# A change to a kernel

A Trainium2 kernel in raw Bass. Each change is traced through the code before it is run; then its result is given, and at the end why.

## The inputs

From the reference program:

~~~python
D_MODEL = 2048
BATCH = 1
SEQ = 256
DEPTH = 1
GRID_W = 64
CTX_LEN = 256
F_WIDTH = D_MODEL // 2
F_GROUPS = 4
F_GW = F_WIDTH // F_GROUPS
M_HEADS = 8
M_WIDTH = D_MODEL // 2
M_DV = M_WIDTH // M_HEADS
M_DK = M_DV // 2
QK_WIDTH = 2 * M_HEADS * M_DK
N_GATES = 4 * M_HEADS
PROJ_WIDTH = F_WIDTH + QK_WIDTH + M_WIDTH + M_WIDTH + N_GATES
MIX_WIDTH = F_WIDTH + M_WIDTH
CHUNK = 64
CONV_K = 3
N_KEYS = 128
N_EXPERTS = N_KEYS * N_KEYS
PEER_HEADS = 8
PEER_TOPK = 16
PEER_QDIM = 256
PEER_BLOCK = 128
N_MOD = 6
EPS = 1e-6
kernel_name = 'hybrid_fnet_mlstm_peer_dit'
_drawn_inputs = setup_inputs
def setup_inputs(seed: int = 0) -> dict:
    key = jax.random.key(seed)
    ks = jax.random.split(key, 20)
    nrm = lambda k, shape, s: jax.random.normal(k, shape, jnp.float32) * s
    L, D = DEPTH, D_MODEL
    f_bias = jnp.linspace(3.0, 6.0, M_HEADS, dtype=jnp.float32)
    i_bias = jnp.zeros((M_HEADS,), jnp.float32)
    gate_base = jnp.concatenate([i_bias, f_bias, i_bias, f_bias])
    return {
        'x': nrm(ks[0], (BATCH, SEQ, D), 1.0),
        'c': nrm(ks[1], (BATCH, D), 1.0),
        'ctx': nrm(ks[2], (BATCH, CTX_LEN, D), 1.0),
        'c_ctx': nrm(ks[3], (D,), 1.0),
        'w_mod': nrm(ks[4], (L, D, N_MOD * D), 0.5 * D ** -0.5),
        'b_mod': nrm(ks[5], (L, N_MOD * D), 0.02),
        'g_norm_mix': 1.0 + nrm(ks[6], (L, D), 0.02),
        'g_norm_ffn': 1.0 + nrm(ks[7], (L, D), 0.02),
        'w_in': nrm(ks[8], (L, D, PROJ_WIDTH), D ** -0.5),
        'b_gate': gate_base + nrm(ks[9], (L, N_GATES), 0.1),
        'conv_qk': nrm(ks[10], (L, CONV_K, CONV_K, QK_WIDTH), 1.0 / CONV_K),
        'g_fourier': 1.0 + nrm(ks[11], (L, F_WIDTH), 0.02),
        'g_mlstm': 1.0 + nrm(ks[12], (L, M_WIDTH), 0.02),
        'w_out': nrm(ks[13], (L, MIX_WIDTH, D), MIX_WIDTH ** -0.5),
        'w_query': nrm(ks[14], (L, D, PEER_HEADS * PEER_QDIM), D ** -0.5),
        'sub_keys': nrm(ks[15], (L, PEER_HEADS, 2, N_KEYS, PEER_QDIM // 2), (PEER_QDIM // 2) ** -0.5),
        'expert_u': nrm(ks[16], (L, N_EXPERTS, D), D ** -0.5),
        'expert_v': nrm(ks[17], (L, N_EXPERTS, D), 1.0),
        'g_final': 1.0 + nrm(ks[18], (D,), 0.02),
    }
def setup_inputs(seed=0):
    import zlib
    import numpy as np
    out = dict(_drawn_inputs(seed))
    spreads = {}
    factors = {'g_norm_mix': 3.939,
     'g_fourier': 46.945,
     'g_mlstm': 74.277,
     'g_final': 23.292,
     'g_norm_ffn': 12.7}
    for name, (base, spread) in spreads.items():
        noise = np.random.default_rng([zlib.crc32(name.encode()), seed]).standard_normal(out[name].shape)
        drawn = base * np.exp(spread * noise) if base else spread * noise
        out[name] = __import__('jax').numpy.asarray(drawn.astype(out[name].dtype))
    for name, factor in factors.items():
        out[name] = (out[name] * factor).astype(out[name].dtype)
    return out
~~~

## The kernel

This version passes the check below. Parts that the changes do not touch are left out, as marked.

~~~python
from contextlib import ExitStack
import numpy as np
import concourse.bass as bass
from concourse import mybir
from concourse.alu_op_type import AluOpType as ALU
F32 = mybir.dt.float32
U32 = mybir.dt.uint32
ACT = mybir.ActivationFunctionType
AX_X = mybir.AxisListType.X
P = 128
D = 2048
KB = D // P
T = 256
TB = T // P
GRID_W = 64
ROWS = T // GRID_W
CH = 512
KH = KB // 2
FW = D // 2
FG = 4
GW = FW // FG
MH = 8
DV = 128
DK = 64
EPS = 1e-6
PH = 8
NK = 128
TOPK = 16
FAR = -1e30
LOWEST = -3e38
FN_BANKS = ((5, 6), (0, 1))
REDUCE_BEHIND = [4, 6, 10, 15, 19, 22, 24, 26, 28, 31]
J0 = 4
SPREAD_ORDER = (0, 2, 1, 3)
RANKS = TB * PH * TOPK
BLOCK_RANKS = PH * TOPK
EARLY = 5
LEAD = 20
LAG = 4
U_SLOTS, V_SLOTS = 6, 7
Y_BLOCKS = [*range(KB // 2, KB), *range(KB // 2)]
Y_BANKS = (0, 1, 3, 4)
PICK_STEPS = 24
C_ID = 0
C_DFT = C_ID + P
C_MASK = C_DFT + 2 * CH
C_IOTA = C_MASK + 2 * P
C_ONE = C_IOTA + 16
C_EPS = C_ONE + 32
C_ZERO = C_EPS + 1
C_SEL = C_ZERO + P
C_ALL = C_SEL + 15
V_C = 0
V_B = 32
V_G = 64
V_CONV = 80
V_ALL = V_CONV + 72
W_IN_CHUNKS = [3, 2, 4, 5, 0, 1, 6, 7]
GATE_ROWS = [0, 64, 32, 96]
NG = 104
MODB = 16
MODB_EARLY, MODB_LATE = 2, 12
def u_slot(r):
    return r % EARLY if r < LEAD else (r - LEAD) % U_SLOTS
U_BEFORE = [max((p for p in range(r) if u_slot(p) == u_slot(r)), default=None) for r in range(RANKS)]
U_LOADS = [sum(u_slot(p) == u_slot(r) for p in range(r + 1)) for r in range(RANKS)]
def constants():
    c = np.zeros((P, C_ALL), np.float32)
    c[:, C_ID:C_ID + P] = np.eye(P)
    for b in range(2):
        a = 2 * np.pi * ((np.outer(b * P + np.arange(P), np.arange(T))) % T) / T
        c[:, C_DFT + b * CH:C_DFT + b * CH + T] = np.cos(a)
        c[:, C_DFT + b * CH + T:C_DFT + (b + 1) * CH] = np.sin(a)
    s, j = np.meshgrid(np.arange(P), np.arange(P), indexing="ij")
# ... lines 75 to 82 left out
def build(nc, x, c, ctx, c_ctx, w_mod, b_mod, g_norm_mix, g_norm_ffn, w_in, b_gate, conv_qk,
          g_fourier, g_mlstm, w_out, w_query, sub_keys, expert_u, expert_v, g_final, consts, out):
    with ExitStack() as stack:
        def sb(name, shape, dt=F32):
            return stack.enter_context(nc.sbuf_tensor(name, shape, dt))
        def sem(name):
            return stack.enter_context(nc.semaphore(name))
        ps = stack.enter_context(nc.psum_tensor("ps", [P, 8, CH], F32))
        ring = sb("ring", [P, 8, D])
        A = sb("A", [P, TB, D])
        B = sb("B", [P, TB, D])
        H = sb("H", [P, KB, CH])
        KT = sb("KT", [P, 4, 2 * T])
        QT = sb("QT", [P, 4, T])
        VX = sb("VX", [P, 4, MH, DV + 1])
        modrow = sb("modrow", [P, D])
        gy = sb("gy", [P, D])
        K = sb("K", [P, C_ALL])
# ... lines 101 to 103 left out
        vec = sb("vec", [P, V_ALL])
        shT = sb("shT", [P, 2, KB])
        gT = sb("gT", [P, 2, KB])
        gsb = sb("gsb", [NG, 2 * T])
        t1 = sb("t1", [40, 2 * T])
# ... lines 109 to 112 left out
        st = sb("st", [P, 64])
        small = sb("small", [P, 16])
        ident = K[:, C_ID:C_ID + P]
        ones32 = K[:, C_ONE:C_ONE + 32]
        eps = K[:, C_EPS:C_EPS + 1]
        zeros = K[:, C_ZERO:C_ZERO + P]
        dft = K[:, C_DFT:C_DFT + 2 * CH].rearrange("p (b n) -> p b n", b=2)
        flat = lambda t: t[:].rearrange("p a b -> p (a b)")
        ringf, Hf, KTf, QTf = flat(ring), flat(H), flat(KT), flat(QT)
        VXf = VX[:].rearrange("p a b c -> p (a b c)")
        W = [ringf[:, i * KH * CH:(i + 1) * KH * CH].rearrange("p (k n) -> p k n", k=KH)
             for i in range(4)]
        rows = flat(acc)[0:32, 0:3 * P]
        moda = VXf[:, 0:2 * D]
        add4 = K[:, C_SEL:C_SEL + 2]
        vecz = flat(acc)[:, CH:2 * CH].rearrange("p (k j) -> p k j", k=KB)
        gate_cols = KTf[:, 0:KB * 4 * MH].rearrange("p (k n) -> p k n", k=KB)
        conv_rows = QTf[0:9, 0:2 * CH]
        kraw = B[:, 0, :].rearrange("p (j t) -> p j t", j=4)
        qraw = B[:, 1, 0:4 * T].rearrange("p (j t) -> p j t", j=4)
        wexp = B[:, 0, :].rearrange("p (d s j) -> p d s j", d=2, s=4)
        hm = B[:, 1, :].rearrange("p (b n) -> p b n", b=2)
        pts = Hf[:, 6144:8192].rearrange("p (r b n) -> p r b n", r=2, b=2)
        tmp = ringf[:, 0:4 * D]
        yT = Hf[:, 0:4096].rearrange("p (k t) -> p k t", k=KB)
        ga1, sh2 = Hf[:, 4096:6144], Hf[:, 6144:8192]
# ... lines 139 to 147 left out
        siu, pos, half = (QTf[:, a:z].bitcast(U32) for a, z in ((768, 800), (800, 816), (816, 832)))
        halff, sv, si = QTf[:, 832:848], QTf[:, 848:880], QTf[:, 880:912]
        top, sel, eflt = QTf[:, 912:928], QTf[:, 928:960], QTf[:, 960:976]
        topd, dots, wgt, act_t, soft = (VXf[:, D + 256 * i:D + 256 * (i + 1)] for i in range(5))
        sums = VXf[:, D + 1280:D + 1296]
        eidx = flat(acc)[:, 0:256].bitcast(U32)
        u_rows = [*(ring[:, 4 + i, :] for i in range(4)), VXf[:, 0:D],
                  qh[:].rearrange("p a b t -> p (a b t)")]
        v_rows = [*(ring[:, i, :] for i in range(4)), Hf[:, 0:D], Hf[:, D:2 * D], modrow[:]]
        wgf = flat(wg)
        diag = wgf[:, 0:4 * P].rearrange("p (s n) -> p s n", s=4)
        mod_dram = nc.dram_tensor("mod_rows", (4, D), F32, kind="Internal").ap()
        names = """ym_ready wg_ready picked pick_step ld_const ld_c ld_rows ld_x ld_ctx ld_wg ld_bg ld_gy ld_bm
        ld_x2 ld_gffn st_mod ld_ga1 ld_sc2 ld_sh2 ld_ga2 ld_keys ld_gfin wg_zero silu_c vec_psum vec_ready vecz_zero vecz_ready moda_free
        modcol_psum mod_ready ssq std rstd xn_ready xT_psum ht_act w_free m_free modb_red
        modb_free proj_free gates_psum abs_ready ln_ready thr_in thr_ready u_ready uT_psum
        uT_ready kconv qconv k_ready q_ready ones_v fn1_done fn1_free fn2_done fn2_free s_done
        diag_in exp_done p_done num_done num_free y_ready yT_psum yT_ready
        g2_ready o_sig hsq out_free x1_ready ssq2 std2 h2_ready h2T_psum h2T_ready keys_psum
        keys_ready q_free score_psum score_ready u_free pair_free
        diag_ready exp_ready soft_ready bank_done ssq3 std3 final_ready stored dve act""".split()
        S = {n: sem(n) for n in names}
        w_ld = [sem(f"w_ld{i}") for i in range(2)]
        m_ld = [sem(f"m_ld{i}") for i in range(2)]
        a_ld = [sem(f"a_ld{i}") for i in range(4)]
        u_ld = [sem(f"u_ld{i}") for i in range(U_SLOTS)]
        v_ld = [sem(f"v_ld{i}") for i in range(V_SLOTS)]
        def chain(engine, name):
            count = [0]
            def link(ins):
                count[0] += 1
                ins.then_inc(S[name], 1)
                engine.wait_ge(S[name], count[0])
            return link
        def dve_chain(engine):
            def steps(n):
                count = [0]
                def step(ins):
                    count[0] += 1
                    assert count[0] <= PICK_STEPS
                    ins.then_inc(S["pick_step"], 1)
                    engine.wait_ge(S["pick_step"], n * PICK_STEPS + count[0])
                return step
            return steps
        block = stack.enter_context(nc.Block())
        @block.sync
        def _(sp):
            sp.dma_start(K[:], consts).then_inc(S["ld_const"], 16)
            def load(piece, src, kh, n0):
                sp.dma_start(W[piece % 2], src[kh * KH * P:(kh + 1) * KH * P, n0].rearrange(
                    "(k p) n -> p k n", p=P)).then_inc(w_ld[piece % 2], 16)
            wm, wi = w_mod[0], w_in[0]
            def load_moda(n):
                for kh in range(2):
                    piece = 2 * n + kh
                    if piece >= 4:
                        sp.wait_ge(S["w_free"], piece - 3)
                    sp.dma_start(W[piece % 4], wm[kh * KH * P:(kh + 1) * KH * P, n * CH:(n + 1) * CH
                                                  ].rearrange("(k p) n -> p k n", p=P)
                                 ).then_inc(a_ld[piece % 4], 16)
            sp.wait_ge(S["ld_c"], 32)
            sp.wait_ge(S["ld_rows"], 48)
            load_moda(0)
            blocks = [(B, ctx, "ld_ctx", 0), (B, ctx, "ld_ctx", 1), (A, x, "ld_x", 0), (A, x, "ld_x", 1)]
            for n, (tile, src, loaded, b) in enumerate(blocks, 1):
                load_moda(n)
                sp.dma_start(tile[:, b, :], src[0, b * P:(b + 1) * P, :]).then_inc(S[loaded], 16)
            for n in range(5, 8):
                load_moda(n)
            for i, n in enumerate(W_IN_CHUNKS):
                for kh in range(2):
                    sp.wait_ge(S["w_free"], 16 + 2 * i + kh - 1 if i else 13 + kh)
                    load(kh, wi, kh, bass.ds(n * CH, CH))
            sp.wait_ge(S["y_ready"], 1)
            for base, src in ((32, w_out[0]), (40, w_query[0])):
                with sp.Fori(0, 4) as n:
                    for kh in range(2):
                        sp.wait_ge(S["w_free"], n * 2 + (base + kh - 1))
                        load(kh, src, kh, bass.ds(n * CH, CH))
            for b in range(TB):
                for n in range(4):
                    sp.wait_ge(S["final_ready"], 4 * b + n + 1)
                    part = slice(n * CH, (n + 1) * CH)
                    sp.dma_start(out[0, b * P:(b + 1) * P, part], B[:, b, part]
                                 ).then_inc(S["stored"], 16)
            sp.wait_ge(S["stored"], 16 * 4 * TB)
        @block.gpsimd
        def _(pool):
            nc.gpsimd.memset(wg[:], 0.0).then_inc(S["wg_zero"], 1)
            nc.gpsimd.memset(bg[:], 0.0).then_inc(S["wg_zero"], 1)
            pool.wait_ge(S["wg_zero"], 2)
            pool.wait_ge(S["w_free"], 2)
            gates0 = 8 * CH
            pool.dma_start(gate_cols, w_in[0][:, gates0:gates0 + 4 * MH].rearrange(
                "(k p) n -> p k n", p=P)).then_inc(S["ld_wg"], 16)
            for g, r in enumerate(GATE_ROWS):
                pool.dma_start(bg[r:r + MH, :], b_gate[0:1, g * MH:(g + 1) * MH].rearrange(
                    "a n -> n a")).then_inc(S["ld_bg"], 16)
            for r in range(4):
                pool.dma_start(modrow[32 * r:32 * r + 1, :], b_mod[0:1, (2 + r) * D:(3 + r) * D]
                               ).then_inc(S["ld_bm"], 16)
            pool.wait_ge(S["ld_wg"], 16)
            for g, r in enumerate(GATE_ROWS):
                nc.gpsimd.tensor_copy(wg[:, :, r:r + MH], gate_cols[:, :, g * MH:(g + 1) * MH]
                                      ).then_inc(S["wg_ready"], 1)
            pool.wait_ge(S["w_free"], 16)
            wm = w_mod[0]
            def load(m, kh):
                pool.dma_start(W[2 + kh], wm[kh * KH * P:(kh + 1) * KH * P,
                                             bass.ds(m * CH + 2 * D, CH)].rearrange(
                    "(k p) n -> p k n", p=P)).then_inc(m_ld[kh], 16)
            for kh in range(2):
                load(0, kh)
            def load_from(m0, m1):
                with pool.Fori(m0, m1) as m:
                    for kh in range(2):
                        pool.wait_ge(S["m_free"], m * 2 + (kh - 1))
                        load(m, kh)
            load_from(1, MODB_LATE + 1)
            pool.dma_start(gy[:, 0:FW], g_fourier.to_broadcast([P, FW])).then_inc(S["ld_gy"], 16)
            pool.dma_start(gy[:, FW:D], g_mlstm.to_broadcast([P, FW])).then_inc(S["ld_gy"], 16)
            def spread(r, dst, loaded):
                pool.dma_start(mod_dram[r:r + 1, :], modrow[32 * r:32 * r + 1, :]
                               ).then_inc(S["st_mod"], 16)
                pool.wait_ge(S["st_mod"], 16 * (SPREAD_ORDER.index(r) + 1))
                pool.dma_start(dst, mod_dram[r:r + 1, :].to_broadcast([P, D])
                               ).then_inc(S[loaded], 16)
            pool.wait_ge(S["modb_free"], MODB_LATE)
            pool.wait_ge(S["w_free"], 32)
            spread(0, ga1, "ld_ga1")
            pool.wait_ge(S["num_done"], 4 * MH)
# ... lines 279 to 293 left out
            def gather(table, rows_, rank, loaded):
                nc.gpsimd.indirect_dma_start(
                    rows_, None, table,
                    bass.IndirectOffsetOnAxis(ap=eidx[:, rank:rank + 1], axis=0)
                ).then_inc(loaded, 16)
            def gather_u(r):
                if r % TOPK == 0:
                    pool.wait_ge(S["picked"], r // TOPK + 1)
                if U_BEFORE[r] is not None:
                    pool.wait_ge(S["u_free"], U_BEFORE[r] + 1)
                gather(expert_u[0], u_rows[u_slot(r)], r, u_ld[u_slot(r)])
            def gather_v(r):
                if r >= V_SLOTS:
                    pool.wait_ge(S["pair_free"], r - V_SLOTS + 1)
                gather(expert_v[0], v_rows[r % V_SLOTS], r, v_ld[r % V_SLOTS])
            pool.wait_ge(S["h2_ready"], 2 * TB)
            for r in range(LEAD):
                gather_u(r)
            pool.wait_ge(S["w_free"], 48)
            pool.wait_ge(S["score_psum"], 8)
            for i in range(LEAD - LAG):
# ... lines 315 to 323 left out
        def _(act):
            link = chain(act, "act")
            nc_a = nc.scalar
            def fnet_out(g):
                act.wait_ge(S["fn2_done"], g + 1)
                for b in range(TB):
                    src = ps[:, (2, 7)[g % 2], b * T:(b + 1) * T]
                    nc_a.copy(A[:, b, g * GW:(g + 1) * GW], src)
                    nc_a.activation(tmp[:, (g * 2 + b) * GW:(g * 2 + b + 1) * GW], src, ACT.Square,
                                    accum_out=st[:, 8 + b * FG + g:9 + b * FG + g]
                                    ).then_inc(S["fn2_free"], 1)
            act.dma_start(rows[0:KB, 0:P], c[0].rearrange("(k p) -> k p", p=P)).then_inc(S["ld_c"], 16)
            act.dma_start(rows[KB:2 * KB, 0:P], c_ctx.rearrange("(k p) -> k p", p=P)
                          ).then_inc(S["ld_c"], 16)
            act.dma_start(rows[0:32, P:2 * P], b_mod[0, 0:2 * D].rearrange("(k p) -> k p", p=P)
                          ).then_inc(S["ld_rows"], 16)
            act.dma_start(rows[0:KB, 2 * P:3 * P], g_norm_mix[0].rearrange("(k p) -> k p", p=P)
                          ).then_inc(S["ld_rows"], 16)
            act.dma_start(conv_rows, conv_qk[0].rearrange("a b n -> (a b) n")
                          ).then_inc(S["ld_rows"], 16)
            act.wait_ge(S["ld_c"], 32)
            nc_a.activation(rows[:, 0:P], rows[:, 0:P], ACT.Silu).then_inc(S["silu_c"], 1)
            act.wait_ge(S["ld_const"], 16)
            for i, (tile, loaded) in enumerate(((B, "ld_ctx"), (A, "ld_x"))):
                act.wait_ge(S[loaded], 32)
                for b in range(TB):
                    o = (2 * i + b) * D
                    nc_a.activation(Hf[:, o:o + D], tile[:, b, :], ACT.Square,
                                    accum_out=st[:, 2 * i + b:2 * i + b + 1]).then_inc(S["ssq"], 1)
            act.wait_ge(S["ssq"], 4)
            nc_a.activation(st[:, 4:8], st[:, 0:4], ACT.Sqrt, bias=eps, scale=1.0 / D
                            ).then_inc(S["std"], 1)
            act.wait_ge(S["mod_ready"], 1)
            for k in range(KB):
                act.wait_ge(S["xT_psum"], k + 1)
                for side, c_ in ((0, 1), (1, 0)):
                    cols = slice(side * T, (side + 1) * T)
                    ins = nc_a.activation(H[:, k, cols], ps[:, k % 6, cols], ACT.Identity,
                                          bias=shT[:, c_, k:k + 1], scale=gT[:, c_, k:k + 1])
                ins.then_inc(S["ht_act"], 1)
            act.wait_ge(S["ld_bg"], 64)
            act.wait_ge(S["gates_psum"], 1)
            nc_a.activation(gsb[:], ps[0:NG, 0, :], ACT.Identity, bias=bg[:]
                            ).then_inc(S["proj_free"], 1)
            group = 1
            for i, n in enumerate(W_IN_CHUNKS[:4]):
                act.wait_ge(S["w_free"], 16 + 2 * (i + 1))
                for j in range(4):
                    bank = ps[:, group % 7, :]
                    if n == 3:
                        dst, src = kraw[:, j, :], bank
                    elif n == 2:
# ... lines 376 to 382 left out
                if n == 2:
                    act.wait_ge(S["abs_ready"], 1)
                    link(nc_a.activation(t2[:], t2[:], ACT.Exp, scale=-1.0))
                    nc_a.activation(t2[:], t2[:], ACT.Ln, bias=K[0:40, C_ONE:C_ONE + 1]
                                    ).then_inc(S["ln_ready"], 1)
            for b in range(4):
# ... lines 389 to 401 left out
            for h in range(MH):
                if h % 2 == 1:
                    i = 4 + h // 2
                    n = W_IN_CHUNKS[i]
                    act.wait_ge(S["w_free"], 16 + 2 * (i + 1))
                    col = n * CH if n < 2 else FW + (n - 6) * CH
                    for b in range(TB):
# ... lines 409 to 437 left out
            nc_a.activation(st[:, 40:56], st[:, 16:32], ACT.Sqrt, bias=eps, scale=1.0 / DV
                            ).then_inc(S["std"], 1)
            fnet_out(FG - 1)
            act.wait_ge(S["fn2_free"], 2 * FG)
            nc_a.activation(st[:, 32:40], st[:, 8:16], ACT.Sqrt, bias=eps, scale=1.0 / GW
                            ).then_inc(S["std"], 1)
            for i, k in enumerate(Y_BLOCKS):
                act.wait_ge(S["yT_psum"], i + 1)
# ... lines 446 to 457 left out
            link(ins)
            nc_a.activation(st[:, 2:4], st[:, 0:2], ACT.Sqrt, bias=eps).then_inc(S["std2"], 1)
            act.wait_ge(S["st_mod"], 16 * 4)
            for i in range(4):
# ... lines 462 to 467 left out
            def soft_of(g):
                act.wait_ge(S["picked"], g + 1)
                nc_a.activation(soft[:, g * TOPK:(g + 1) * TOPK], topd[:, g * TOPK:(g + 1) * TOPK],
                                ACT.Exp, accum_out=sums[:, g:g + 1]).then_inc(S["exp_ready"], 1)
            for n in range(4):
                act.wait_ge(S["w_free"], 40 + 2 * (n + 1))
                for i in range(2):
                    nc_a.copy(qh[:, n % 2, 2 * i:2 * i + 2, :],
# ... lines 476 to 485 left out
            def weight_of(r):
                act.wait_ge(S["u_free"], r + 1)
                link(nc_a.activation(act_t[:, r:r + 1], dots[:, r:r + 1], ACT.Gelu_apprx_tanh))
                link(nc_a.activation(wgt[:, r:r + 1], act_t[:, r:r + 1], ACT.Copy,
                                     scale=soft[:, r:r + 1]))
                if r >= 4:
                    act.wait_ge(S["pair_free"], r - 3)
                nc_a.activation(diag[:, r % 4, :], ident, ACT.Copy, scale=wgt[:, r:r + 1]
                                ).then_inc(S["diag_ready"], 1)
            def final_std(b):
                for n in range(4):
                    act.wait_ge(S["ssq3"], 4 * b + n + 1)
                    cols = slice(n * CH, (n + 1) * CH)
                    ins = nc_a.activation(A[:, b, cols], B[:, b, cols], ACT.Square,
                                          accum_out=st[:, 8 + n:9 + n])
                link(ins)
                link(nc_a.activation(st[:, 16:20], st[:, 8:12], ACT.Identity, scale=1.0 / D,
                                     accum_out=st[:, b:b + 1]))
                nc_a.activation(st[:, 2 + b:3 + b], st[:, b:b + 1], ACT.Sqrt, bias=eps
                                ).then_inc(S["std3"], 1)
            for g in range(TB * PH):
                act.wait_ge(S["soft_ready"], g + 1)
                for r in range(g * TOPK, (g + 1) * TOPK):
                    weight_of(r)
                    if r % TOPK == 3 and 2 <= g + 1 < TB * PH:
                        soft_of(g + 1)
                if g == PH + 1:
                    final_std(0)
            link(nc_a.activation(st[:, 20:21], eps, ACT.Sqrt))
            final_std(1)
        @block.tensor
        def _(pe):
            mm, tr = nc.tensor.matmul, nc.tensor.transpose
            pe.wait_ge(S["ld_const"], 16)
            pe.wait_ge(S["silu_c"], 1)
            pe.wait_ge(S["ld_rows"], 48)
            tr(ps[:, 7, V_C:V_C + 32], rows[:, 0:P], ident[0:32, 0:32])
            tr(ps[:, 7, V_B:V_B + 32], rows[:, P:2 * P], ident[0:32, 0:32])
            tr(ps[:, 7, V_G:V_G + KB], rows[0:KB, 2 * P:3 * P], ident[0:KB, 0:KB])
            for j in range(8):
                ins = tr(ps[:, 7, V_CONV + 9 * j:V_CONV + 9 * j + 9],
                         conv_rows[:, j * P:(j + 1) * P], ident[0:9, 0:9])
            ins.then_inc(S["vec_psum"], 1)
            def partial_mod(n):
                pe.wait_ge(S["moda_free"], n + 1)
                for kh in range(2):
                    piece = 2 * n + kh
                    pe.wait_ge(a_ld[piece % 4], 16 * (piece // 4 + 1))
                    for k in range(KH):
                        kk, g = kh * KH + k, 32 * (k % 4)
                        ins = mm(ps[g:g + 32, n % 2, :], vecz[:, kk, :], W[piece % 4][:, k, :],
                                 start=kk < 4, stop=kk >= KB - 4)
                    ins.then_inc(S["w_free"], 1)
            def columns_of_mod(n):
                pe.wait_ge(S["moda_free"], 2 + n + 1)
                for j in range(4 * n, 4 * n + 4):
                    ins = mm(ps[:, 7, 2 * j:2 * j + 2], moda[:, j * P:(j + 1) * P], add4,
                             start=True, stop=True)
                return ins
            pe.wait_ge(S["vecz_ready"], 1)
            for n in range(8):
                partial_mod(n)
                if n >= 1:
                    columns_of_mod(n - 1)
            columns_of_mod(7).then_inc(S["modcol_psum"], 1)
            pe.wait_ge(S["xn_ready"], 4)
            for k in range(KB):
                if k >= 6:
                    pe.wait_ge(S["ht_act"], k - 5)
                for b in range(4):
                    src = (B, A)[b // 2][:, b % 2, k * P:(k + 1) * P]
                    ins = tr(ps[:, k % 6, b * P:(b + 1) * P], src, ident)
                ins.then_inc(S["xT_psum"], 1)
            pe.wait_ge(S["ht_act"], KB)
            pe.wait_ge(S["wg_ready"], 4)
            for k in range(KB):
                ins = mm(ps[0:NG, 0, :], wg[:, k, :], H[:, k, :], start=k == 0, stop=k == KB - 1)
            ins.then_inc(S["gates_psum"], 1)
            def reduce_modb(m):
                pe.wait_ge(S["m_free"], 2 * (m + 1))
                if m >= 1:
                    pe.wait_ge(S["modb_free"], m)
                r = 32 * (m // 4)
                mm(ps[r:r + 32, 7, :], ones32, acc[:, m % 2, :], start=True, stop=True
                   ).then_inc(S["modb_red"], 1)
            def project(i, kh, banks):
                n = W_IN_CHUNKS[i]
                pe.wait_ge(w_ld[kh], 16 * (i + 1))
                for j, number in enumerate(banks):
                    if kh == 0 and i < 4 and 4 * i + j + 1 >= 7:
                        pe.wait_ge(S["proj_free"], 4 * i + j + 1 - 6)
                    bank = ps[:, number, :]
                    for k in range(KH):
                        kk = kh * KH + k
                        flags = dict(start=kk == 0, stop=kk == KB - 1)
                        if n == 3:
                            ins = mm(bank, W[kh][:, k, j * P:(j + 1) * P], H[:, kk, :], **flags)
                        elif n == 2:
                            ins = mm(bank[:, 0:T], W[kh][:, k, j * P:(j + 1) * P],
                                     H[:, kk, T:2 * T], **flags)
                        else:
                            b = j if i < 4 else 2 + j
                            ins = mm(bank, H[:, kk, b * P:(b + 1) * P], W[kh][:, k, :], **flags)
                    if j == len(banks) - 1:
                        ins.then_inc(S["w_free"], 1)
                    if (step := 8 * i + 4 * kh + j) in REDUCE_BEHIND and i < 4:
                        reduce_modb(MODB_EARLY + REDUCE_BEHIND.index(step))
# ... lines 593 to 648 left out
            def positions(g):
                if g >= 2:
                    pe.wait_ge(S["fn1_free"], 2 * (g - 1))
                for b in range(2):
                    for t in range(TB):
                        ins = mm(ps[:, FN_BANKS[g % 2][b], :],
                                 A[:, t, g * GW + b * P:g * GW + (b + 1) * P], dft[:, t, :],
                                 start=t == 0, stop=t == TB - 1)
                ins.then_inc(S["fn1_done"], 1)
            def channels(g):
                pe.wait_ge(S["fn1_free"], 2 * (g + 1))
                if g >= 2:
                    pe.wait_ge(S["fn2_free"], 2 * (g - 1))
                for t in range(TB):
                    for i in range(4):
                        part, b = i // 2, i % 2
                        ins = mm(ps[:, (2, 7)[g % 2], t * T:(t + 1) * T],
                                 pts[:, g % 2, b, part * T + t * P:part * T + (t + 1) * P],
                                 dft[:, b, part * T:(part + 1) * T], start=i == 0, stop=i == 3)
                ins.then_inc(S["fn2_done"], 1)
# ... lines 669 to 671 left out
            values(MH - 1)
            pe.wait_ge(S["modb_free"], MODB_LATE)
            for g in range(FG):
                if g + 1 < FG:
                    positions(g + 1)
                channels(g)
            pe.wait_ge(S["ym_ready"], 1)
            pe.wait_ge(S["num_free"], 2 * MH)
            for i, k in enumerate(Y_BLOCKS):
# ... lines 681 to 689 left out
            with pe.Fori(0, 2) as n2:
                for par in range(2):
                    for b in range(TB):
                        pe.wait_ge(S["out_free"], n2 * 4 + (2 * par + b + 1))
                    for kh in range(2):
                        pe.wait_ge(w_ld[kh], n2 * 32 + 16 * (8 + par + 1))
                        for b in range(TB):
                            for k in range(KH):
                                kk = kh * KH + k
                                ins = mm(ps[:, 2 * par + b, :], yT[:, kk, b * P:(b + 1) * P],
                                         W[kh][:, k, :], start=kk == 0, stop=kk == KB - 1)
                        ins.then_inc(S["w_free"], 1)
                    pe.wait_ge(S["m_free"], n2 * 4 + 2 * (MODB_LATE + par + 1))
                    pe.wait_ge(S["modb_free"], n2 * 2 + (MODB_LATE + par))
                    mm(ps[96:P, 7, :], ones32, acc[:, par, :], start=True, stop=True
                       ).then_inc(S["modb_red"], 1)
            pe.wait_ge(S["ld_keys"], 16)
            pe.wait_ge(S["out_free"], 4 + 8)
# ... lines 708 to 721 left out
            for n in range(4):
                if n >= 2:
                    pe.wait_ge(S["q_free"], 2 * (n - 1))
                for kh in range(2):
                    pe.wait_ge(w_ld[kh], 16 * (12 + n + 1))
                    for j in range(4):
                        for k in range(KH):
                            kk = kh * KH + k
                            ins = mm(ps[:, 2 * (n % 2) + j // 2, (j % 2) * T:(j % 2 + 1) * T],
                                     W[kh][:, k, j * P:(j + 1) * P], h2T[:, kk, :],
                                     start=kk == 0 and j % 2 == 0, stop=kk == KB - 1,
                                     skip_group_check=True)
                    ins.then_inc(S["w_free"], 1)
                pe.wait_ge(S["q_free"], 2 * (n + 1))
                for b in range(TB):
# ... lines 737 to 757 left out
        def _(dve):
            v = nc.vector
            link = chain(dve, "dve")
            def modb(m):
                for kh in range(2):
                    dve.wait_ge(m_ld[kh], 16 * (m + 1))
                    for k in range(KH):
                        kk = kh * KH + k
                        a = acc[:, m % 2, :]
                        s = vec[:, kk:kk + 1]
                        if kk == 0:
                            ins = v.tensor_scalar(a, W[2 + kh][:, k, :], s, None, ALU.mult)
                        else:
                            ins = v.scalar_tensor_tensor(out=a, in0=W[2 + kh][:, k, :], scalar=s,
                                                         in1=a, op0=ALU.mult, op1=ALU.add)
                        if k == KH - 1:
                            ins.then_inc(S["m_free"], 1)
                            dve.wait_ge(S["m_free"], 2 * m + kh + 1)
                        else:
                            link(ins)
            v.memset(small[:, 0:1], 0.0).then_inc(S["moda_free"], 2)
            v.memset(vecz[:], 0.0).then_inc(S["vecz_zero"], 1)
            dve.wait_ge(S["vec_psum"], 1)
            v.tensor_copy(vec[:], ps[:, 7, 0:V_ALL]).then_inc(S["vec_ready"], 1)
            dve.wait_ge(S["vec_ready"], 1)
            dve.wait_ge(S["vecz_zero"], 1)
            v.tensor_copy(vecz[:, :, 0:2], vec[:, 0:2 * KB].rearrange("p (c k) -> p k c", c=2)
                          ).then_inc(S["vecz_ready"], 1)
            def norm_tokens():
                dve.wait_ge(S["std"], 1)
                v.reciprocal(st[:, 8:12], st[:, 4:8]).then_inc(S["rstd"], 1)
                dve.wait_ge(S["rstd"], 1)
                for i, tile in enumerate((B, A)):
                    for b in range(TB):
                        v.tensor_scalar(tile[:, b, :], tile[:, b, :], st[:, 8 + 2 * i + b:9 + 2 * i + b],
                                        None, ALU.mult).then_inc(S["xn_ready"], 1)
            for n in range(8):
                dve.wait_ge(S["w_free"], 2 * n + 2)
                v.tensor_copy(moda[:, n * CH:(n + 1) * CH], ps[:, n % 2, :]
                              ).then_inc(S["moda_free"], 1)
                if n == 5:
                    norm_tokens()
            dve.wait_ge(S["modcol_psum"], 1)
            dve.wait_ge(S["vec_ready"], 1)
            cols = ps[:, 7, 0:4 * KB].rearrange("p (a k c) -> p a c k", a=2, c=2)
            bias = vec[:, V_B:V_B + 32].rearrange("p (a k) -> p a k", a=2)
            for c_ in range(2):
                v.tensor_tensor(shT[:, c_, :], cols[:, 0, c_, :], bias[:, 0, :], ALU.add)
                link(v.tensor_tensor(gT[:, c_, :], cols[:, 1, c_, :], bias[:, 1, :], ALU.add))
                ins = v.scalar_tensor_tensor(out=gT[:, c_, :], in0=gT[:, c_, :], scalar=1.0,
                                             in1=vec[:, V_G:V_G + KB], op0=ALU.add, op1=ALU.mult)
                if c_ == 1:
                    ins.then_inc(S["mod_ready"], 1)
            def modb_out(m):
                dve.wait_ge(S["modb_red"], m + 1)
                r = 32 * (m // 4)
                row = modrow[r:r + 1, (m % 4) * CH:(m % 4 + 1) * CH]
                v.tensor_tensor(row, ps[r:r + 1, 7, :], row, ALU.add).then_inc(S["modb_free"], 1)
            def conv_k(j):
                taps = vec[:, V_CONV + 9 * (4 + j):V_CONV + 9 * (5 + j)]
                link(v.tensor_scalar(KT[:, j, 0:T], kraw[:, j, 0:T], taps[:, 4:5], None, ALU.mult))
                link(v.scalar_tensor_tensor(out=KT[:, j, 1:T], in0=kraw[:, j, 0:T - 1],
                                            scalar=taps[:, 3:4], in1=KT[:, j, 1:T],
                                            op0=ALU.mult, op1=ALU.add))
                link(v.scalar_tensor_tensor(out=KT[:, j, 0:T - 1], in0=kraw[:, j, 1:T],
                                            scalar=taps[:, 5:6], in1=KT[:, j, 0:T - 1],
                                            op0=ALU.mult, op1=ALU.add))
                conv_grid(KT[:, j, T:2 * T], kraw[:, j, T:2 * T], taps, "kconv")
            def conv_grid(dst, src, taps, done):
# ... lines 827 to 842 left out
            def gates():
                fg = t1
                dve.wait_ge(S["proj_free"], 1)
                link(v.tensor_copy(fg[:], gsb[64:104, :]))
                link(v.scalar_tensor_tensor(out=t2[:], in0=fg[:], scalar=-1.0, in1=fg[:],
                                            op0=ALU.mult, op1=ALU.max))
                v.tensor_scalar(t1[:], fg[:], 0.0, None, ALU.min).then_inc(S["abs_ready"], 1)
            def scans():
# ... lines 851 to 872 left out
                v.tensor_tensor(t2[:, T:2 * T], t2[:, T:2 * T], t1[:, T:2 * T], ALU.add
                                ).then_inc(S["thr_in"], 1)
            dve.wait_ge(S["ld_bm"], 64)
            jobs = {J0: lambda: (gates(), dve.wait_ge(S["proj_free"], 5), conv_k(0))}
            for j in range(1, 4):
# ... lines 878 to 897 left out
            def diagonals(h):
                dve.wait_ge(S["s_done"], h + 1)
                for d in range(2):
                    for b in range(2):
                        w = wexp[:, d, 2 + b, b * P:(b + 1) * P]
                        ins = v.scalar_tensor_tensor(
                            out=w, in0=ps[:, 2, d * T + b * P:d * T + (b + 1) * P],
                            scalar=uT[:, 2 + b, 32 * d + h:32 * d + h + 1],
                            in1=K[:, C_MASK + d * P:C_MASK + (d + 1) * P], op0=ALU.add, op1=ALU.add)
                    ins.then_inc(S["diag_in"], 1)
# ... lines 908 to 921 left out
            def flat2(ap):
                return ap.rearrange("p s j -> p (s j)")
# ... lines 924 to 955 left out
            dve.wait_ge(S["o_sig"], 1)
            dve.wait_ge(S["ld_gy"], 32)
            for b in range(TB):
                ins = v.tensor_tensor(A[:, b, FW:D], A[:, b, FW:D], gy[:, FW:D], ALU.mult)
            link(ins)
            dve.wait_ge(S["std"], 2)
            link(v.reciprocal(st[:, 40:56], st[:, 40:56]))
            for b in range(TB):
                for h in range(MH):
                    a = A[:, b, FW + h * DV:FW + (h + 1) * DV]
                    ins = v.scalar_tensor_tensor(out=a, in0=hm[:, b, h * DV:(h + 1) * DV],
                                                 scalar=st[:, 40 + b * MH + h:41 + b * MH + h], in1=a,
                                                 op0=ALU.mult, op1=ALU.mult)
            ins.then_inc(S["ym_ready"], 1)
            dve.wait_ge(S["std"], 3)
            link(v.reciprocal(st[:, 32:40], st[:, 32:40]))
            for b in range(TB):
# ... lines 973 to 985 left out
            for n in range(4):
                modb(MODB_LATE + n)
                if n >= 1:
                    modb_out(MODB_LATE + n - 1)
                dve.wait_ge(S["w_free"], 32 + 2 * n + 2)
                for b in range(TB):
                    o = B[:, b, n * CH:(n + 1) * CH]
# ... lines 993 to 995 left out
                    dve.wait_ge(S["out_free"], 4 + 2 * n + b + 1)
                    v.tensor_tensor(o, o, t, ALU.add).then_inc(S["x1_ready"], 1)
            modb_out(MODB - 1)
            dve.wait_ge(S["g2_ready"], 1)
# ... lines 1000 to 1011 left out
            def pick(g, n):
                step = steps(n)
                def top16(values, indices, src, scratch):
                    dve.nop(nofuse=True)
                    step(v.max(values[:, 0:8], src))
                    dve.nop(nofuse=True)
                    v.max_index(indices[:, 0:8], values[:, 0:8], src)
                    step(v.match_replace(scratch, values[:, 0:8], src, LOWEST))
                    dve.nop(nofuse=True)
                    step(v.max(values[:, 8:16], scratch))
                    dve.nop(nofuse=True)
                    return v.max_index(indices[:, 8:16], values[:, 8:16], scratch)
# ... lines 1024 to 1045 left out
                v.tensor_tensor(topd[:, g * TOPK:(g + 1) * TOPK], top,
                                top[:, 0:1].to_broadcast([P, TOPK]), ALU.subtract)
                v.tensor_copy(eidx[:, g * TOPK:(g + 1) * TOPK], eflt).then_inc(S["picked"], 1)
                dve.wait_ge(S["picked"], n + 1)
            def norm_soft(g):
                dve.wait_ge(S["exp_ready"], g + 1)
                link(v.reciprocal(sums[:, g:g + 1], sums[:, g:g + 1]))
                cols = slice(g * TOPK, (g + 1) * TOPK)
                v.tensor_scalar(soft[:, cols], soft[:, cols], sums[:, g:g + 1], None, ALU.mult
                                ).then_inc(S["soft_ready"], 1)
            def dot(r):
                rows_u = u_rows[u_slot(r)]
                dve.wait_ge(u_ld[u_slot(r)], 16 * U_LOADS[r])
                v.scalar_tensor_tensor(
                    out=rows_u, in0=rows_u, scalar=1.0, in1=A[:, r // BLOCK_RANKS, :],
                    op0=ALU.mult, op1=ALU.mult, accum_out=dots[:, r:r + 1]
                ).then_inc(S["u_free"], 1)
            def add_peer(b):
                for n in range(4):
                    if b == 0:
                        dve.wait_ge(S["pair_free"], BLOCK_RANKS)
                    else:
                        dve.wait_ge(S["bank_done"], n + 1)
                    cols = slice(n * CH, (n + 1) * CH)
                    bank = ps[:, 4 * b + n, :]
                    link(v.tensor_tensor(bank, bank, ga2[:, cols], ALU.mult))
                    v.tensor_tensor(B[:, b, cols], B[:, b, cols], bank, ALU.add
                                    ).then_inc(S["ssq3"], 1)
            def final_norm(b):
                dve.wait_ge(S["std3"], b + 1)
                link(v.reciprocal(st[:, 4 + b:5 + b], st[:, 2 + b:3 + b]))
                for n in range(4):
                    cols = slice(n * CH, (n + 1) * CH)
                    v.scalar_tensor_tensor(out=B[:, b, cols], in0=B[:, b, cols],
                                           scalar=st[:, 4 + b:5 + b], in1=gy[:, cols],
                                           op0=ALU.mult, op1=ALU.mult
                                           ).then_inc(S["final_ready"], 1)
# ... lines 1083 to 1107 left out
INPUTS = ["x", "c", "ctx", "c_ctx", "w_mod", "b_mod", "g_norm_mix", "g_norm_ffn", "w_in", "b_gate",
          "conv_qk", "g_fourier", "g_mlstm", "w_out", "w_query", "sub_keys", "expert_u", "expert_v",
          "g_final"]
def kernel(**inputs):
    from concourse import bacc
    from concourse.bass_utils import run_bass_kernel_spmd
    nc = bacc.Bacc("TRN2", target_bir_lowering=False, num_devices=1)
    arrays = {f"in_{n}": np.ascontiguousarray(inputs[n]) for n in INPUTS}
    arrays["in_consts"] = constants()
    args = [nc.dram_tensor(n, a.shape, mybir.dt.from_np(a.dtype), kind="ExternalInput").ap()
            for n, a in arrays.items()]
    out = nc.dram_tensor("out_x", (1, T, D), F32, kind="ExternalOutput").ap()
    build(nc, *args, out)
    result = run_bass_kernel_spmd(nc, [arrays], core_ids=[0])
    return result.results[0]["out_x"]
~~~

## The check

Each version is built for the chip and then run in the instruction-level simulator with its race detector on. The run must end, and the outputs must be finite and agree with the reference within bounds. A version can fail by a data race, a semaphore race, a deadlock, NaN or inf, wrong values, a read of memory that it has not written, or a refusal by the build. The simulator fills memory that was never written with NaN and refuses most reads of bytes that still belong to an earlier tile.

## Change 1, to the kernel above

~~~diff
--- before.py
+++ after.py
@@ -29,7 +29,7 @@
 FAR = -1e30
 LOWEST = -3e38
 FN_BANKS = ((5, 6), (0, 1))
-REDUCE_BEHIND = [4, 6, 10, 15, 19, 22, 24, 26, 28, 31]
+REDUCE_BEHIND = [1, 4, 6, 10, 15, 19, 22, 24, 26, 28, 31]
 J0 = 4
 SPREAD_ORDER = (0, 2, 1, 3)
 RANKS = TB * PH * TOPK
@@ -59,7 +59,8 @@
 GATE_ROWS = [0, 64, 32, 96]
 NG = 104
 MODB = 16
-MODB_EARLY, MODB_LATE = 2, 12
+MODB_EARLY, MODB_LATE = 1, 12
+MODA_N, MODA_COLS, MODA_K = 4, 2 * CH, KB // 4
 def u_slot(r):
     return r % EARLY if r < LEAD else (r - LEAD) % U_SLOTS
 U_BEFORE = [max((p for p in range(r) if u_slot(p) == u_slot(r)), default=None) for r in range(RANKS)]
@@ -122,6 +123,8 @@
         VXf = VX[:].rearrange("p a b c -> p (a b c)")
         W = [ringf[:, i * KH * CH:(i + 1) * KH * CH].rearrange("p (k n) -> p k n", k=KH)
              for i in range(4)]
+        WA = [ringf[:, i * KH * CH:(i + 1) * KH * CH].rearrange("p (k n) -> p k n", k=MODA_K)
+              for i in range(4)]
         rows = flat(acc)[0:32, 0:3 * P]
         moda = VXf[:, 0:2 * D]
         add4 = K[:, C_SEL:C_SEL + 2]
@@ -157,9 +160,9 @@
         wgf = flat(wg)
         diag = wgf[:, 0:4 * P].rearrange("p (s n) -> p s n", s=4)
         mod_dram = nc.dram_tensor("mod_rows", (4, D), F32, kind="Internal").ap()
-        names = """ym_ready wg_ready picked pick_step ld_const ld_c ld_rows ld_x ld_ctx ld_wg ld_bg ld_gy ld_bm
+        names = """ym_ready wg_ready picked pick_step ld_id ld_const ld_c ld_rows ld_x ld_ctx ld_wg ld_bg ld_gy ld_bm
         ld_x2 ld_gffn st_mod ld_ga1 ld_sc2 ld_sh2 ld_ga2 ld_keys ld_gfin wg_zero silu_c vec_psum vec_ready vecz_zero vecz_ready moda_free
-        modcol_psum mod_ready ssq std rstd xn_ready xT_psum ht_act w_free m_free modb_red
+        modcol_psum mod_ready ssq std rstd xn_ready xT_psum ht_act ht_dve w_free m_free modb_red
         modb_free proj_free gates_psum abs_ready ln_ready thr_in thr_ready u_ready uT_psum
         uT_ready kconv qconv k_ready q_ready ones_v fn1_done fn1_free fn2_done fn2_free s_done
         diag_in exp_done p_done num_done num_free y_ready yT_psum yT_ready
@@ -192,28 +195,29 @@
         block = stack.enter_context(nc.Block())
         @block.sync
         def _(sp):
-            sp.dma_start(K[:], consts).then_inc(S["ld_const"], 16)
+            sp.dma_start(ident, consts[:, C_ID:C_ID + P]).then_inc(S["ld_id"], 16)
             def load(piece, src, kh, n0):
                 sp.dma_start(W[piece % 2], src[kh * KH * P:(kh + 1) * KH * P, n0].rearrange(
                     "(k p) n -> p k n", p=P)).then_inc(w_ld[piece % 2], 16)
             wm, wi = w_mod[0], w_in[0]
-            def load_moda(n):
-                for kh in range(2):
-                    piece = 2 * n + kh
-                    if piece >= 4:
-                        sp.wait_ge(S["w_free"], piece - 3)
-                    sp.dma_start(W[piece % 4], wm[kh * KH * P:(kh + 1) * KH * P, n * CH:(n + 1) * CH
-                                                  ].rearrange("(k p) n -> p k n", p=P)
-                                 ).then_inc(a_ld[piece % 4], 16)
-            sp.wait_ge(S["ld_c"], 32)
-            sp.wait_ge(S["ld_rows"], 48)
+            def load_moda(piece):
+                n, part = piece // 4, piece % 4
+                if piece >= 4:
+                    sp.wait_ge(S["w_free"], piece - 3)
+                k0 = part * MODA_K * P
+                sp.dma_start(WA[part], wm[k0:k0 + MODA_K * P, n * MODA_COLS:(n + 1) * MODA_COLS
+                                          ].rearrange("(k p) n -> p k n", p=P)
+                             ).then_inc(a_ld[part], 16)
             load_moda(0)
+            load_moda(1)
+            sp.dma_start(K[:, P:C_ALL], consts[:, P:C_ALL]).then_inc(S["ld_const"], 16)
             blocks = [(B, ctx, "ld_ctx", 0), (B, ctx, "ld_ctx", 1), (A, x, "ld_x", 0), (A, x, "ld_x", 1)]
             for n, (tile, src, loaded, b) in enumerate(blocks, 1):
-                load_moda(n)
+                load_moda(2 * n)
+                load_moda(2 * n + 1)
                 sp.dma_start(tile[:, b, :], src[0, b * P:(b + 1) * P, :]).then_inc(S[loaded], 16)
-            for n in range(5, 8):
-                load_moda(n)
+            for piece in range(10, 4 * MODA_N):
+                load_moda(piece)
             for i, n in enumerate(W_IN_CHUNKS):
                 for kh in range(2):
                     sp.wait_ge(S["w_free"], 16 + 2 * i + kh - 1 if i else 13 + kh)
@@ -356,11 +360,9 @@
             act.wait_ge(S["mod_ready"], 1)
             for k in range(KB):
                 act.wait_ge(S["xT_psum"], k + 1)
-                for side, c_ in ((0, 1), (1, 0)):
-                    cols = slice(side * T, (side + 1) * T)
-                    ins = nc_a.activation(H[:, k, cols], ps[:, k % 6, cols], ACT.Identity,
-                                          bias=shT[:, c_, k:k + 1], scale=gT[:, c_, k:k + 1])
-                ins.then_inc(S["ht_act"], 1)
+                nc_a.activation(H[:, k, 0:T], ps[:, k % 6, 0:T], ACT.Identity,
+                                bias=shT[:, 1, k:k + 1], scale=gT[:, 1, k:k + 1]
+                                ).then_inc(S["ht_act"], 1)
             act.wait_ge(S["ld_bg"], 64)
             act.wait_ge(S["gates_psum"], 1)
             nc_a.activation(gsb[:], ps[0:NG, 0, :], ACT.Identity, bias=bg[:]
@@ -516,7 +518,7 @@
         @block.tensor
         def _(pe):
             mm, tr = nc.tensor.matmul, nc.tensor.transpose
-            pe.wait_ge(S["ld_const"], 16)
+            pe.wait_ge(S["ld_id"], 16)
             pe.wait_ge(S["silu_c"], 1)
             pe.wait_ge(S["ld_rows"], 48)
             tr(ps[:, 7, V_C:V_C + 32], rows[:, 0:P], ident[0:32, 0:32])
@@ -528,35 +530,40 @@
             ins.then_inc(S["vec_psum"], 1)
             def partial_mod(n):
                 pe.wait_ge(S["moda_free"], n + 1)
-                for kh in range(2):
-                    piece = 2 * n + kh
-                    pe.wait_ge(a_ld[piece % 4], 16 * (piece // 4 + 1))
-                    for k in range(KH):
-                        kk, g = kh * KH + k, 32 * (k % 4)
-                        ins = mm(ps[g:g + 32, n % 2, :], vecz[:, kk, :], W[piece % 4][:, k, :],
-                                 start=kk < 4, stop=kk >= KB - 4)
+                for part in range(4):
+                    pe.wait_ge(a_ld[part], 16 * (n + 1))
+                    for k in range(MODA_K):
+                        kk, g = part * MODA_K + k, 32 * k
+                        for hf in range(2):
+                            ins = mm(ps[g:g + 32, 2 * (n % 2) + hf, :], vecz[:, kk, :],
+                                     WA[part][:, k, hf * CH:(hf + 1) * CH],
+                                     start=part == 0, stop=part == 3)
                     ins.then_inc(S["w_free"], 1)
             def columns_of_mod(n):
                 pe.wait_ge(S["moda_free"], 2 + n + 1)
-                for j in range(4 * n, 4 * n + 4):
+                for j in range(8 * n, 8 * n + 8):
                     ins = mm(ps[:, 7, 2 * j:2 * j + 2], moda[:, j * P:(j + 1) * P], add4,
                              start=True, stop=True)
                 return ins
             pe.wait_ge(S["vecz_ready"], 1)
-            for n in range(8):
+            for n in range(MODA_N):
                 partial_mod(n)
+                if n == 1:
+                    pe.wait_ge(S["ld_const"], 16)
                 if n >= 1:
                     columns_of_mod(n - 1)
-            columns_of_mod(7).then_inc(S["modcol_psum"], 1)
+            columns_of_mod(MODA_N - 1).then_inc(S["modcol_psum"], 1)
             pe.wait_ge(S["xn_ready"], 4)
             for k in range(KB):
                 if k >= 6:
                     pe.wait_ge(S["ht_act"], k - 5)
+                    pe.wait_ge(S["ht_dve"], k - 5)
                 for b in range(4):
                     src = (B, A)[b // 2][:, b % 2, k * P:(k + 1) * P]
                     ins = tr(ps[:, k % 6, b * P:(b + 1) * P], src, ident)
                 ins.then_inc(S["xT_psum"], 1)
             pe.wait_ge(S["ht_act"], KB)
+            pe.wait_ge(S["ht_dve"], KB)
             pe.wait_ge(S["wg_ready"], 4)
             for k in range(KB):
                 ins = mm(ps[0:NG, 0, :], wg[:, k, :], H[:, k, :], start=k == 0, stop=k == KB - 1)
@@ -791,11 +798,13 @@
                     for b in range(TB):
                         v.tensor_scalar(tile[:, b, :], tile[:, b, :], st[:, 8 + 2 * i + b:9 + 2 * i + b],
                                         None, ALU.mult).then_inc(S["xn_ready"], 1)
-            for n in range(8):
-                dve.wait_ge(S["w_free"], 2 * n + 2)
-                v.tensor_copy(moda[:, n * CH:(n + 1) * CH], ps[:, n % 2, :]
-                              ).then_inc(S["moda_free"], 1)
-                if n == 5:
+            for n in range(MODA_N):
+                dve.wait_ge(S["w_free"], 4 * n + 4)
+                for hf in range(2):
+                    o = (2 * n + hf) * CH
+                    ins = v.tensor_copy(moda[:, o:o + CH], ps[:, 2 * (n % 2) + hf, :])
+                ins.then_inc(S["moda_free"], 1)
+                if n == 2:
                     norm_tokens()
             dve.wait_ge(S["modcol_psum"], 1)
             dve.wait_ge(S["vec_ready"], 1)
@@ -808,6 +817,11 @@
                                              in1=vec[:, V_G:V_G + KB], op0=ALU.add, op1=ALU.mult)
                 if c_ == 1:
                     ins.then_inc(S["mod_ready"], 1)
+            dve.wait_ge(S["mod_ready"], 1)
+            for k in range(KB):
+                dve.wait_ge(S["xT_psum"], k + 1)
+                v.tensor_scalar(H[:, k, T:2 * T], ps[:, k % 6, T:2 * T], gT[:, 0, k:k + 1],
+                                shT[:, 0, k:k + 1], ALU.mult, ALU.add).then_inc(S["ht_dve"], 1)
             def modb_out(m):
                 dve.wait_ge(S["modb_red"], m + 1)
                 r = 32 * (m // 4)
~~~

### Trace

1. The diff in order.
   - `REDUCE_BEHIND` gains 1 in front, and `MODB_EARLY` goes from 2 to 1.
   - `MODA_N, MODA_COLS, MODA_K` = 4, 1024, 4. `WA` is a second view of `ring`.
   - New semaphores are `ld_id` and `ht_dve`.
   - sync: the `K` load is split in two, the `ld_c` and `ld_rows` waits go, and modulation loads become 16 pieces of 4 k-blocks by 1024 columns.
   - ACT: it writes only `H[:, k, 0:T]`.
   - PE: it waits `ld_id` first and `ld_const` later. `partial_mod` uses banks 0 to 3, columns come 8 per trip, and two `ht_dve` waits are added.
   - DVE: two copies per trip, `norm_tokens` at n == 2, and a new loop writing `H[:, k, T:2 * T]`.

2. Early reductions. Index arithmetic is `MODB_EARLY + REDUCE_BEHIND.index(step)`. Before, step 4 gave 2, step 6 gave 3 and step 31 gave 11. Now step 1 gives 1, step 4 gives 1+1 = 2, step 6 gives 3 and step 31 gives 1+10 = 11. Only m = 1 moves, to i=0, kh=0, j=1, and the late ones still start at 12. `reduce_modb(1)` waits `m_free` 4 and `modb_free` 1. The DVE job loop and the caller for m = 0 are left out. Job 4 waits `proj_free` 5, which needs chunk 0 complete, and chunk 0 needs reductions 1, 2 and 3, as it did before. No printed line makes a new cycle.

3. `WA` geometry. One piece is MODA_K * MODA_COLS = 4 * 1024 = 4096 floats, equal to KH * CH = 8 * 512, so `WA[i]` covers exactly the bytes of `W[i]`. Columns n*1024 with n up to 3 end at 4096 = 2D. Rows `k0 = part * 512` end at 2048. All is in bounds.

4. Load reuse. Piece 4 (n=1, part 0) waits `w_free` 1, the increment after part 0 of n=0. Piece 9 waits 6, where PE has finished piece 5, the former owner of `WA[1]`. Piece 15 waits 12, after piece 11. PE waits `a_ld[part]` at 16*(n+1), and each load on that semaphore is issued only after the earlier one was waited for and consumed, so two DMAs never fill one count together. Total `w_free` is 16, as before. The later `w_in` waits of 13 and 14 follow pieces 12 and 13, which held `W[0]` and `W[1]`. Pool's wait of 16 frees `W[2]` and `W[3]`. Counts agree.

5. Constants. Could something read `K` beyond the identity too early? The first transposes use `ident` only, behind `ld_id`. `add4` is first read in `columns_of_mod(0)` in trip n=1, just after `pe.wait_ge(S["ld_const"], 16)`. `ones32` comes later on PE. ACT waits `ld_const` before `eps`. DVE's printed reads of `K` lie behind `modcol_psum`, which follows PE's wait. The two DMAs write disjoint columns, 0:128 and 128 on. Closed.

6. The removed sync waits. `rows` lies in `acc`, `conv_rows` in `QT`, while sync now loads `K` and `ring`. None overlap. PE itself waits `silu_c` and `ld_rows`, so the readers stay covered.

7. Accumulation in `partial_mod`. For each k in 0..3, g = 0, 32, 64, 96, and hf picks a bank. Part 0 starts and parts 1 to 3 add in. Each bank × quadrant holds one group, so a start clears no other group's bits; the Trainium skill's PSUM page says a first matmul clears its bank over the quadrants it writes. Output is 32 partitions by 512 floats, one bank. Operand `vecz[:, kk, :]` has 32 columns. Correct.

8. Bank and `moda` handshakes. `moda_free` starts at 2. Trip 0 waits 1, trip 1 waits 2, trip 2 waits 3 (copy of banks 0 and 1 done), trip 3 waits 4 (copy of banks 2 and 3 done). `columns_of_mod(3)` waits 6, the fourth copy, before the k = 0..3 transposes overwrite banks 0 to 3. DVE waits `w_free` 4, 8, 12, 16. The increment sits on the second copy; VectorE is strict FIFO by the Trainium skill's PSUM page, and its two destinations are disjoint. Columns j = 8n..8n+7 reach `2*31+2` = 64 in bank 7, matching `4 * KB`.

9. `norm_tokens` at n == 2. Is there a cycle? It waits `std`, hence the four token loads. The last follows pieces 8 and 9, which need `w_free` 5 and 6. DVE already saw 12, so those loads have been issued. PE's trip 3 needs `moda_free` 4, given earlier, and `columns_of_mod(2)` needs 5, incremented before `norm_tokens`. No cycle.

10. The `H` split. ACT keeps side 0 with index 1; DVE takes side 1 with index 0, the old pairing. `tensor_scalar` computes in * gT + shT with two fp32 `[P, 1]` scalars, one PSUM input and an SBUF output, all legal. DVE waits `mod_ready`, so `shT` and `gT` are complete; ACT waits it too.

11. Reuse of transpose banks. Transpose k=6 waits `ht_act` 1 and `ht_dve` 1, so both readers of bank 0 are done; k=15 waits 10 on both. Gates wait both at 16, which also covers PE reads of `H`. The earlier ACT squares into `Hf` are covered through `std`, which DVE waited on.

12. Both engines read bank `k % 6` after the same `xT_psum` count, with no order between them. Is this a conflict? The columns differ and neither writes. The Trainium skill's PSUM page warns that silicon counts reads against reads in one bank × quadrant as a collision. For the check, no byte has an unordered write: each PE write is fenced on both sides. A detector keyed to banks whatever the access kind would object. This stays the main risk, and the printed lines do not establish that such a pair of reads is refused.

13. Weighing. Loads, counts, constants and bank reuse all close. The riskiest access is the new DVE read of `ps[:, k % 6, T:2 * T]` beside ACT's, closed against writes by `pe.wait_ge(S["ht_dve"], k - 5)`. The hidden `modb` loop leaves a small doubt. The forecast is a pass, with a bank conflict in step 12 as the chief alternative.

Verdict before the run: it passes the check (chance of passing: 64 in 100).

### Result

The version failed with a data race.

~~~text
PsumBankConflict: PSUM bank conflict (core 0): DVE READ(ps) and the earlier Activation READ(ps) both use PSUM bank 0, partitions 0-31, and nothing orders them: the earlier instruction is Activation instruction #12 and engine DVE is only synchronized with Activation instructions through #11.
Prior Instruction I-2359 : ACT Activation wait:S[xT_psum]>=1 out=[dt.float32@H_set:[[8192, 128], [1, 256]]] in=[dt.float32@ps_set:[[4096, 128], [1, 256]], dt.float32@shT_set+16:[[32, 128], [1, 1]], dt.float32@gT_set+16:[[32, 128], [1, 1]], 0] func=ActivationFunctionType.Identity  update:S[ht_act]++1
Current Instruction I-7705 : DVE TensorScalarPtr wait:S[xT_psum]>=1 out=[dt.float32@H_set+256:[[8192, 128], [1, 256]]] in=[dt.float32@ps_set+256:[[4096, 128], [1, 256]], dt.float32@gT_set:[[32, 128], [1, 1]], dt.float32@shT_set:[[32, 128], [1, 1]]] op0=AluOpType.mult reverse0=False op1=AluOpType.add reverse1=False apply_transpose=False is_tensor_scalar_addr=False is_scalar_tensor_tensor=False is_tensor_tensor_scan=False negate_second_output=False  update:S[ht_dve]++1
~~~

## Trying a fix

Step 12 found this fault: Activation instruction #12 (I-2359) and DVE I-7705 both wait `xT_psum` 1 and read bank 0, with DVE synchronized only through #11. A repair can order the two reads in every trip; waiting on the existing `ht_act` count keeps the split.

~~~diff
--- before.py
+++ after.py
@@ -821,4 +821,5 @@
             for k in range(KB):
                 dve.wait_ge(S["xT_psum"], k + 1)
+                dve.wait_ge(S["ht_act"], k + 1)
                 v.tensor_scalar(H[:, k, T:2 * T], ps[:, k % 6, T:2 * T], gT[:, 0, k:k + 1],
                                 shT[:, 0, k:k + 1], ALU.mult, ALU.add).then_inc(S["ht_dve"], 1)
~~~

`ht_act` reaches k + 1 only after ACT has read bank `k % 6`, so DVE reads it second. ACT returns to that bank at k + 6, behind a PE transpose fenced by `ht_dve` k + 1. ACT never waits for DVE within a trip, so no cycle appears, and counts reach 16. The left-out callers around `MODB_EARLY` may still hide a second fault; that risk is modest. Chance of passing: 88 in 100.

The patched version passed the check.

The run confirms that one added wait orders the two reads and that the check then finds nothing else; the patched version was not run on a chip. The patch cures the fault. It gives up the overlap of both engines on one block, while ACT may still read block k + 1 beside DVE on block k. The kept DVE wait on `xT_psum` is now implied by `ht_act`. The feared fault around `MODB_EARLY` did not show.

## Why change 1 failed

The deciding rule is in the Trainium skill's PSUM page: accesses by two different engines to one bank × quadrant at the same time collide, reads against reads and disjoint columns included. Each block's 512 floats fill one 2 KiB bank. Before the change ACT alone read both halves, in its own queue order, so no second reader needed ordering. By the skill page a chip would be harmed wherever the two unordered reads overlap in time: `PSUM_COLLISION`, with colliding readers mostly getting wrong data (not run).

The trace in hindsight. Step 12 went wrong in its weighing. It found the exact pair, said there was "no order between them", and cited the page's statement on reads against reads. It set that aside with "The columns differ and neither writes" and "no byte has an unordered write", which are true but do not excuse the pair, and with the claim that the printed lines "do not establish that such a pair of reads is refused", though it kept a bank conflict as the main risk. The page's rule goes by bank × quadrant and the race detector's result agrees, so the shared `xT_psum` wait already decided the case. Step 13 repeated the error: it counted bank reuse as closed and forecast a pass, while the `ht_dve` wait that it names closes the access only against PE's writes and does not order ACT against DVE. Step 11 is true of PE's overwrites but left that pair out; the patched version keeps those fences and adds the missing order between the readers. The counts in steps 4 and 8 hold.

To carry over. When a change brings a second engine to a PSUM bank, as when the reading of one bank is split between ScalarE and VectorE, check that waits order the two engines on each bank × quadrant that they share; disjoint columns and read-only access do not excuse the pair.
